# A change to a kernel

A Trainium2 kernel in raw Bass. Each change is traced through the code before it is run; then its result is given, and at the end why.

## The inputs

From the reference program:

~~~python
D_MODEL = 1024
BATCH = 1
SEQ = 256
DEPTH = 2
N_MIXERS = 4
D_FF = 2816
EPS = 1e-6
S5_GROUP = 16
S5_GROUPS = D_MODEL // S5_GROUP
S5_STATE = 64
DT_MIN = 1e-3
DT_MAX = 1e-1
CONV_W = 31
GM_CHUNK = 128
GM_E = 2 * D_MODEL
GM_HEADS = 8
HEAD_DIM = 64
AT_HEADS = D_MODEL // HEAD_DIM
PATTERNS = ((128, 1), (512, 4), (2048, 16))
N_PATTERNS = len(PATTERNS)
BLOCK = 128
NUM_BUCKETS = 32
MAX_DISTANCE = 2048
N_A_LAYERS = DEPTH // 2
N_B_LAYERS = DEPTH - N_A_LAYERS
ALPHA = (2.0 * DEPTH) ** 0.25
BETA = (8.0 * DEPTH) ** -0.25
LN_EPS = 1e-5
NEG_INF = -1e30
RET_HEADS = 4
RET_QK_DIM = D_MODEL // RET_HEADS
RET_V_DIM = 2 * D_MODEL // RET_HEADS
RET_CHUNK = 128
RET_IN = 2 * RET_HEADS * RET_QK_DIM + 2 * RET_HEADS * RET_V_DIM
NSA_HEADS = 16
NSA_GROUPS = 4
NSA_REP = NSA_HEADS // NSA_GROUPS
NSA_HEAD_DIM = D_MODEL // NSA_HEADS
N_BRANCH = 3
CMP_STRIDE = 16
CMP_LEN = 2 * CMP_STRIDE
CMP_HIDDEN = 256
SLC_BLOCK = 64
SLC_TOPK = 16
WINDOW = 512
Q_BLOCK = 128
PEER_HEADS = 8
def setup_inputs(seed=0):
    out = dict(first_inputs(seed))
    for name, value in second_inputs(seed + 1).items():
        if name != "x":
            out[name + "_2"] = value
    return out
def setup_inputs(seed=0):
    import zlib
    import numpy as np
    out = dict(_drawn_inputs(seed))
    spreads = {}
    factors = {'s5_a_re': 200.0,
     's5_b_glu': 8.0,
     'cv_b_in': 6.198,
     'cv_dw_b': 3.854,
     'cv_ln_b': 6.541,
     'cv_b_out': 4.499,
     'ada_b_2': 3.247,
     'kv_ada_b_2': 29.218,
     'cmp_pe_2': 8.0,
     'cmp_b1_2': 64.0,
     's5_a_im': 15.884,
     's5_log_dt': 15.933,
     's5_b_re': 23.762,
     's5_b_im': 24.406,
     's5_c_re': 23.658,
     's5_c_im': 24.693}
    for name, (base, spread) in spreads.items():
        noise = np.random.default_rng([zlib.crc32(name.encode()), seed]).standard_normal(out[name].shape)
        drawn = base * np.exp(spread * noise) if base else spread * noise
        out[name] = jnp.asarray(drawn.astype(out[name].dtype))
    for name, factor in factors.items():
        out[name] = (out[name] * factor).astype(out[name].dtype)
    return out
~~~

## The kernel

This version passes the check below. Parts that the changes do not touch are left out, as marked.

~~~python
from contextlib import ExitStack, contextmanager
import numpy as np
import concourse.bass as bass
from concourse import mybir
ALU = mybir.AluOpType
ACT = mybir.ActivationFunctionType
AX = mybir.AxisListType
F32 = mybir.dt.float32
F32R = mybir.dt.float32r
U32 = mybir.dt.uint32
I32 = mybir.dt.int32
P = 128
D = 1024
KC = D // P
T = 256
TT = T // P
FF = 2816
TILE = 1024
RING = 4
HALVES = 4
HALF = TILE // 2
EPS = 1e-6
# ... lines 23 to 26 left out
ST = D // GH * STATE // P
# ... lines 28 to 30 left out
NH = NG * NR
CS, CL, CHID = 16, 32, 256
NCMP = T // CS - 1
# ... lines 34 to 39 stand in the diff
MOD_AT = 10240
MOD_FFN01, MOD_FFN10, MOD_FFN11 = (0, 5, 14336), (5, 5, 19456), (10, 4, 16384)
COLS = {}
_at = 0
for _name, _n in (("norm_pre", 6 * KC), ("s5_d", KC), ("s5_b_glu", KC), ("cv_b_in", 2 * KC), ("cv_dw", TAPS * KC),
# ... lines 45 to 48 left out
ROWS = {}
for _i, _name in enumerate(["post00", "post01", "post02", "post10", "post11", "post12", "cv_b_out"]
                           + [f"ln_{a}{l}{j}" for l in range(2) for j in range(2) for a in "gb"]):
    ROWS[_name] = _i
class Kernel:
    pass
class Ring:
    def __init__(self, k, total):
        self.k, self.total = k, total
        self.landed = [k.nc.alloc_semaphore(f"landed{j}") for j in range(RING)]
        self.hi_done = k.nc.alloc_semaphore("hi_done")
# ... lines 60 to 66 stand in the diff
        return first
    def part(self, n, half, lo):
        return self.k.parts[:, (2 * n + half) % HALVES, lo, :]
    def raw(self, n, half):
        return self.k.ring[:, n % RING, half * HALF:(half + 1) * HALF]
    def wait_split(self, pe, n, half, i=0):
        pe.wait_ge(self.lo_done, 2 * n + half + 1 + 2 * RING * i)
    def wait_used(self, eng, n, more=0):
        eng.wait_ge(self.used, 2 * n + 2 + 2 * more)
    def split_hi(self, act, n, i=0):
        act.wait_ge(self.landed[n % RING], 16 * (n // RING + 1) + 16 * i)
        for half in range(2):
            if not known(i) or n >= 2:
                act.wait_ge(self.used, 2 * n + half - HALVES + 1 + 2 * RING * i)
            act.activation(self.part(n, half, 0), self.raw(n, half), ACT.Copy).then_inc(self.hi_done, 1)
    def split_lo(self, v, n, i=0):
        for half in range(2):
            v.wait_ge(self.hi_done, 2 * n + half + 1 + 2 * RING * i)
            v.tensor_tensor(self.part(n, half, 1), self.raw(n, half), self.part(n, half, 0).bitcast(F32),
                            ALU.subtract).then_inc(self.lo_done, 1)
    def lo_parts(self, eng, first, begin, end):
        if begin:
            eng.wait_ge(self.lo_done, 2 * (first + begin))
# ... lines 90 to 96 stand in the diff
        end = min(self.total, self.next + RING)
        n = self.issued
        def load(n, i=0):
            if not known(i) or n >= RING:
                sp.wait_ge(self.lo_done, 2 * (n - RING) + 2 + 2 * RING * i)
            sp.dma_start(self.k.ring[:, n % RING, :], self.k.dram["wts"][n + i * RING]).then_inc(self.landed[n % RING], 16)
# ... lines 103 to 105 left out
        turns = (end - n) // RING
        if turns > 1:
            with sp.Fori(0, turns) as i:
                for j in range(RING):
                    load(n + j, i)
            n += turns * RING
        while n < end:
# ... lines 113 to 120 stand in the diff
    k.stages += 1
    sems = {n: nc.alloc_semaphore(f"{n}_{k.stages}") for n in names.split()}
    with nc.Block(no_gpsimd_drain=True) as block:
        yield sems, block
    nc.clear_and_free_semaphores(list(sems.values()))
    nc.all_engine_barrier()
class Steps:
    def __init__(self, eng, sem):
        self.eng, self.sem, self.n = eng, sem, 0
# ... lines 130 to 132 left out
    def wait(self):
        self.eng.wait_ge(self.sem, self.n)
    def link(self, ins):
        self.done(ins)
        self.wait()
def known(v):
    return isinstance(v, int)
# ... lines 140 to 147 left out
        first = full * unroll
    else:
        first = unroll
    for f in range(first, n):
        body(f, f % unroll, f // unroll)
def col(k, name, i):
    at = COLS[name]
    return k.cols[:, at + i:at + i + 1] if known(i) else k.cols[:, bass.ds(i + at, 1)]
def bc(ap, shape):
    return ap.broadcast_to(shape)
def to_columns(k, rms=None, mod=None):
    with stage(k, "squared eps_in rooted scaled normed turned dve hi") as (s, block):
        @block.sync
        def _(sp):
            k.w.stream(sp)
        @block.scalar
        def _(act):
            if rms is not None:
                for tt in range(TT):
                    act.activation(k.tmp[:, tt, :], k.x[:, tt, :], ACT.Square, scale=1.0 / 32,
                                   accum_out=k.stat[:, tt:tt + 1]).then_inc(s["squared"], 1)
                    act.wait_ge(s["eps_in"], tt + 1)
                    act.activation(k.stat[:, 4 + tt:5 + tt], k.stat[:, 2 + tt:3 + tt], ACT.Sqrt).then_inc(s["rooted"], 1)
            for kp in range(4):
                act.wait_ge(s["turned"], kp + 1)
                for kc in (2 * kp, 2 * kp + 1):
                    at = (kc % 2) * T
                    scale = col(k, "norm_pre", rms * KC + kc) if rms is not None else 1.0
                    act.activation(k.hT[:, 0, kc, :], k.ps[:, 4 + kp, at:at + T], ACT.Copy, scale=scale).then_inc(s["hi"], 1)
        @block.gpsimd
        def _(pool):
            if mod is not None:
                pool.wait_ge(s["scaled"], 1)
                pool.tensor_tensor(k.tmp[:, 0, :], k.tmp[:, 0, :], mod[1], ALU.add).then_inc(s["normed"], 1)
# ... lines 182 to 218 left out
        def _(sp):
            k.w.stream(sp)
        @block.tensor
        def _(pe):
            for c2 in range(KC // 2):
                for c in (2 * c2, 2 * c2 + 1):
                    for tt in range(TT):
                        at = (c % 2) * T + tt * P
                        last = pe.transpose(k.ps[:, 4 + c2, at:at + P], src[:, tt, c * P:(c + 1) * P], k.ident[:, :])
                last.then_inc(s["turned"], 1)
        two = lambda ap: ap.rearrange("p (c t) -> p c t", c=2)
        @block.scalar
        def _(act):
            for c2 in range(KC // 2):
                act.wait_ge(s["turned"], c2 + 1)
                act.activation(k.hT[:, 0, 2 * c2:2 * c2 + 2, :], two(k.ps[:, 4 + c2, :]), ACT.Copy).then_inc(s["hi"], 1)
        @block.vector
        def _(v):
            for c2 in range(KC // 2):
                v.wait_ge(s["hi"], c2 + 1)
                v.tensor_tensor(k.hT[:, 1, 2 * c2:2 * c2 + 2, :], two(k.ps[:, 4 + c2, :]),
                                k.hT[:, 0, 2 * c2:2 * c2 + 2, :].bitcast(F32), ALU.subtract)
def split_columns(k, src, n=KC):
    with stage(k, "hi") as (s, block):
        dst = [part(k, p, n, src.shape[2]) for p in range(2)]
        @block.sync
        def _(sp):
            k.w.stream(sp)
        @block.scalar
        def _(act):
            for h in range(2):
                c = slice(h * n // 2, (h + 1) * n // 2)
                act.activation(dst[0][:, c], src[:, c], ACT.Copy).then_inc(s["hi"], 1)
        @block.vector
        def _(v):
            for h in range(2):
                c = slice(h * n // 2, (h + 1) * n // 2)
                v.wait_ge(s["hi"], h + 1)
                v.tensor_tensor(dst[1][:, c], src[:, c], dst[0][:, c].bitcast(F32), ALU.subtract)
# ... lines 258 to 261 left out
        last = pe.matmul(out, a(x), b(y), start=start and x + y == 0, stop=stop and x == 1)
    return last
def residual_rms(k, row, coef, bias_row=None):
    with stage(k, "g_in b_in squared eps_in rooted dve biased") as (s, block):
        @block.sync
        def _(sp):
            sp.dma_start(k.row[:, 0, :], k.dram["rows"][ROWS[row]]).then_inc(s["g_in"], 16)
            if bias_row:
                sp.dma_start(k.row[:, 1, :], k.dram["rows"][ROWS[bias_row]]).then_inc(s["b_in"], 16)
            k.w.stream(sp)
        def y(b):
            if bias_row:
                return k.tmp[:, b // 2, (b % 2) * 512:(b % 2 + 1) * 512]
            return k.ps[:, b, :]
# ... lines 276 to 312 left out
def residual_ln(k, gate, ln_g, ln_b, early=()):
    with stage(k, "g_in b_in rooted eps_in centred gained dve") as (s, block):
        @block.sync
        def _(sp):
            sp.dma_start(k.row[:, 0, :], k.dram["rows"][ROWS[ln_g]]).then_inc(s["g_in"], 16)
            sp.dma_start(k.row[:, 1, :], k.dram["rows"][ROWS[ln_b]]).then_inc(s["b_in"], 16)
            k.w.stream(sp, early)
        @block.scalar
        def _(act):
            for tt in range(TT):
                act.wait_ge(s["eps_in"], tt + 1)
                act.activation(k.stat[:, 34 + tt:35 + tt], k.stat[:, 32 + tt:33 + tt], ACT.Sqrt).then_inc(s["rooted"], 1)
        @block.gpsimd
        def _(pool):
            pool.wait_ge(s["centred"], 1)
            pool.wait_ge(s["g_in"], 16)
            pool.wait_ge(s["b_in"], 16)
            pool.tensor_tensor(k.x[:, 0, :], k.x[:, 0, :], k.row[:, 0, :], ALU.mult).then_inc(s["gained"], 1)
            pool.wait_ge(s["gained"], 1)
            pool.tensor_tensor(k.x[:, 0, :], k.x[:, 0, :], k.row[:, 1, :], ALU.add)
        @block.vector
        def _(v):
            st = Steps(v, s["dve"])
            stats = lambda tt: k.stat[:, 12 * tt:12 * tt + 12]
            mean = lambda tt: k.stat[:, 24 + 2 * tt:25 + 2 * tt]
            def gated(tt):
# ... lines 339 to 349 left out
            def centre(tt):
                v.wait_ge(s["rooted"], tt + 1)
                st.link(v.reciprocal(k.stat[:, 36 + tt:37 + tt], k.stat[:, 34 + tt:35 + tt]))
                v.tensor_scalar(k.x[:, tt, :], k.x[:, tt, :], mean(tt), k.stat[:, 36 + tt:37 + tt],
                                ALU.subtract, ALU.mult).then_inc(s["centred"], 1)
# ... lines 355 to 362 left out
            v.wait_ge(s["g_in"], 16)
            v.wait_ge(s["b_in"], 16)
# ... lines 365 to 371 stand in the diff
            act_first(act)
# ... lines 373 to 392 stand in the diff
def row_product(k, pe, n, out, lhsT, start, stop, i=0):
    for half in range(2):
        k.w.wait_split(pe, n, half, i)
# ... lines 396 to 404 stand in the diff
        @block.tensor
        def _(pe):
# ... lines 407 to 425 stand in the diff
                g, kc = f // KC, f % KC
                if g >= 2 and kc == 0:
                    pe.wait_ge(s["stored"], 4 * (g - 1))
                row_product(k, pe, first + f, lambda tt, half: k.ps[:, 4 * (g % 2) + 2 * tt + half, :],
                            lambda lo, tt: k.hT[:, lo, kc, tt * P:(tt + 1) * P],
                            start and kc == 0, stop and kc == KC - 1)
        def after(act, f):
            if f % KC == KC - 1:
                g = f // KC
                k.w.wait_used(act, first + f)
# ... lines 436 to 442 stand in the diff
        self.k, self.row, self.rows, self.n = k, first_row, rows, KC * rows
        self.acc = [k.big[:, at + D * r:at + D * r + D] for r in range(rows)]
        self.issued = self.summed = 0
    def tile(self, m):
        at = MOD_AT + D * (m % MOD_BUFS)
        return self.k.big[:, at:at + D]
    def load(self, act, s):
# ... lines 450 to 453 left out
        if m % KC == 0:
            act.dma_start(self.acc[m // KC], self.k.dram["mod_bias"][self.row + m // KC]).then_inc(s["mod_bias"], 16)
        if m >= MOD_BUFS:
            act.wait_ge(s["mod_used"], m - MOD_BUFS + 1)
        act.dma_start(self.tile(m), self.k.dram["mod_wts"][self.row * KC + m]).then_inc(s[f"mod_landed{m % MOD_BUFS}"], 16)
    def add(self, v, s):
# ... lines 460 to 463 left out
        kc, acc = m % KC, self.acc[m // KC]
# ... lines 465 to 484 left out
class ModRows:
    def __init__(self, k, parts, kept, banks, s):
        self.k, self.kept, self.banks, self.s = k, kept, banks, s
        self.rows = [(p.row + r, p.acc[r]) for p in parts for r in range(p.rows)]
# ... lines 489 to 509 left out
class HeldUps:
    def __init__(self, k, n, func, dst, bank, s):
        self.k, self.n, self.func, self.dst, self.bank, self.s = k, n, func, dst, bank, s
        self.first = k.w.take(n)
    def tensor(self, pe):
        def item(f, j, i):
# ... lines 516 to 531 left out
def held_downs(k, items, src):
    first = k.w.take(items)
    with stage(k, "gated_hi gated") as (s, block):
        @block.sync
        def _(sp):
            k.w.stream(sp)
        @block.tensor
        def _(pe):
            def item(f, j, i):
                pe.wait_ge(s["gated"], f + 1)
                row_product(k, pe, first + j, lambda tt, half: k.ps[:, 2 * tt + half, :],
                            lambda lo, tt: k.gatedT[:, j % 2, lo, tt * P:(tt + 1) * P], known(f) and f == 0, False, i)
            rounds(pe, items, RING, item)
        @block.scalar
        def _(act):
            def item(f, j, i):
                k.w.split_hi(act, first + j, i)
            rounds(act, items, RING, item)
        @block.vector
        def _(v):
            def item(f, j, i):
                k.w.split_lo(v, first + j, i)
            rounds(v, items, RING, item)
        @block.gpsimd
        def _(pool):
            def item(f, j):
# ... lines 558 to 560 left out
                pool.tensor_tensor(k.gatedT[:, j % 2, 0, :], a, bc(k.iota[:, 0:1], [P, T]), ALU.subtract).then_inc(s["gated_hi"], 1)
                pool.wait_ge(s["gated_hi"], f + 1)
                pool.tensor_tensor(k.gatedT[:, j % 2, 1, :], a, k.gatedT[:, j % 2, 0, :].bitcast(F32),
                                   ALU.subtract).then_inc(s["gated"], 1)
            for f in range(items):
# ... lines 566 to 581 stand in the diff
        def _(pe):
            def up(f, bank, n, i):
# ... lines 584 to 590 stand in the diff
                            lambda lo, tt: k.gatedT[:, buf, lo, tt * P:(tt + 1) * P], start, stop, turns(i))
            def both(g, j, i):
                n = steady + j * per
                up(g + 2, (j + 2) % 4, n, i)
                down(g, j % 2, n + ups, i, start=start and known(g) and g == 0)
            up(0, 0, first, 0)
            up(1, 1, first + ups, 0)
# ... lines 598 to 609 stand in the diff
            post(0, 0)
            for g in range(items - 2):
                post(g + 1, (g + 1) % BODY)
# ... lines 613 to 620 stand in the diff
                post(g + 1, j + 1)
                for u in range(per):
                    split(eng, steady + j * per + u, turns(i))
            rounds(eng, items - 2, BODY, one)
            post(items - 1, items - 1)
# ... lines 626 to 628 left out
        def _(act):
            def item(f, j):
                if known(f) and f == 0:
                    k.w.wait_used(act, first + ups - 1)
                elif known(f) and f == 1:
                    k.w.wait_used(act, first + 2 * ups - 1)
                else:
                    k.w.wait_used(act, steady + ups - 1 - 2 * per, f * per)
                if not known(f) or f >= 2:
# ... lines 638 to 655 stand in the diff
                pool.wait_ge(s["multiplied"], f + 1)
                if not known(f) or f >= 2:
                    k.w.wait_used(pool, steady + per - 1 - 2 * per, f * per)
                pool.tensor_tensor(k.gatedT[:, j % 2, 0, :], k.acted[:, j % 2, :], bc(k.iota[:, 0:1], [P, T]),
                                   ALU.subtract).then_inc(s["gated_hi"], 1)
                pool.wait_ge(s["gated_hi"], f + 1)
                pool.tensor_tensor(k.gatedT[:, j % 2, 1, :], k.acted[:, j % 2, :], k.gatedT[:, j % 2, 0, :].bitcast(F32),
                                   ALU.subtract).then_inc(s["gated"], 1)
# ... lines 664 to 673 stand in the diff
    return k.big[:, 26624:26624 + 40 * ST].rearrange("p (n s) -> p n s", s=ST)
class ScanTables:
    sems = "bc_in dt_exp mag_exp red sines zeroed table"
    def __init__(self, k):
        big = k.big
# ... lines 679 to 689 left out
    def scalar(self, act, n, s):
        par = self.par
        if n == 0:
            for m, dst in enumerate(self.bc_in):
                act.dma_start(dst, self.k.dram["s5_bc"][m]).then_inc(s["bc_in"], 16)
# ... lines 695 to 709 left out
    def work(self, v, s):
        k, par, cosT, sinT, prod, bx, cx = self.k, self.par, self.cosT, self.sinT, self.prod, self.bx, self.cx
        st = Steps(v, s["table"])
        q = lambda n: par[:, n, :]
        tt = lambda o, a, b, op: st.link(v.tensor_tensor(q(o), q(a), q(b), op))
# ... lines 715 to 774 left out
        for n in range(8):
# ... lines 776 to 779 left out
            for r in range(many):
                rows = slice(r * ST // many, (r + 1) * ST // many)
                cb, sb = (bc(q(a)[:, rows].unsqueeze(2), [P, ST // many, m]) for a in (pc, psn))
# ... lines 783 to 813 left out
def s5(k):
    big = k.big
    uT = big[:, 0:2048].rearrange("p (c t) -> p c t", c=KC)
# ... lines 817 to 824 left out
    at, bt, zin = (big[:, 22528 + 512 * n:23040 + 512 * n] for n in range(3))
    z2 = [k.tmp[:, 0, 512 * n:512 * n + 512] for n in range(2)]
# ... lines 827 to 834 stand in the diff
            k.w.stream(sp)
        @block.tensor
        def _(pe):
            for n in range(2):
                for c in range(KC):
                    last = pe.transpose(k.ps[:, 2 * n + c // 4, (c % 4) * P:(c % 4 + 1) * P],
                                        bx[n][:, 4 * c:4 * c + 4, :].rearrange("p s h -> p (s h)"), k.ident[:, :])
                last.then_inc(s["turned"], 1)
        @block.vector
        def _(v):
            for n in range(2):
                v.wait_ge(s["turned"], n + 1)
                v.tensor_copy(bT[n], k.ps[:, 2 * n:2 * n + 2, :].rearrange("p b (c m) -> p (b c) m", m=P))
    with stage(k, "bu_ready bu_read dve zed by_cos by_sin back_re back_im y_ready y_read gel") as (s, block):
        @block.sync
        def _(sp):
            k.w.stream(sp)
        @block.tensor
        def _(pe):
            def bu(t):
                c, j = t // 4, t % 4
                rows = slice(32 * j, 32 * j + 32)
# ... lines 857 to 881 left out
        def _(v):
# ... lines 883 to 890 left out
            for t in range(ST):
                v.wait_ge(s["bu_ready"], t + 1)
                cb, sb = (bc(x[:, t, :].unsqueeze(1), [P, 2, T]) for x in (cosT, sinT))
# ... lines 894 to 915 left out
        def _(pool):
            for t in range(ST):
# ... lines 918 to 928 left out
                pool.tensor_tensor(st2[u][:, 0:T], ga[u][:, 0:T], gb[u][:, T:2 * T], ALU.subtract).then_inc(s["back_re"], 1)
                pool.tensor_tensor(st2[u][:, T:2 * T], ga[u][:, T:2 * T], gb[u][:, 0:T], ALU.add).then_inc(s["back_im"], 1)
        @block.scalar
        def _(act):
            for c in range(KC):
                act.wait_ge(s["y_ready"], 4 * c + 4)
                act.activation(yT[:, c, :], uT[:, c, :], ACT.Copy, scale=col(k, "s5_d", c)).then_inc(s["gel"], 1)
                act.wait_ge(s["gel"], c + 1)
                act.activation(cy[:, c, :], k.ps[:, c % 2, 0:T], ACT.Copy).then_inc(s["y_read"], 1)
    with stage(k, "sum") as (s, block):
        @block.vector
        def _(v):
            v.tensor_tensor(yT, yT, cy, ALU.add).then_inc(s["sum"], 1)
        @block.scalar
        def _(act):
            act.wait_ge(s["sum"], 1)
            act.activation(yT, yT, ACT.Gelu_apprx_tanh)
    split_columns(k, yT)
    project_columns(k, KC, lambda act, f, ps: act.activation(uT[:, f, :], ps, ACT.Sigmoid, bias=col(k, "s5_b_glu", f)))
    with stage(k, "gated") as (s, block):
        @block.vector
# ... lines 950 to 957 stand in the diff
    L = PAD + T
    a = big[:, 0:2048].rearrange("p (c t) -> p c t", c=KC)
    g = big[:, 2048:4096].rearrange("p (c t) -> p c t", c=KC)
    zp = big[:, 4096:4096 + KC * L].rearrange("p (c t) -> p c t", c=KC)
    z = big[:, 8192:10240].rearrange("p (c t) -> p c t", c=KC)
    sq = big[:, 10240:12288].rearrange("p (c t) -> p c t", c=KC)
# ... lines 964 to 973 stand in the diff
        def _(sp):
            k.w.stream(sp)
        @block.vector
        def _(v):
# ... lines 978 to 991 left out
            mean = bc(k.ps[:, 4, 0:T].unsqueeze(1), [P, KC, T])
            v.tensor_tensor(z, z, mean, ALU.subtract).then_inc(s["centred"], 1)
# ... lines 994 to 997 left out
            v.wait_ge(s["rooted"], 1)
# ... lines 999 to 1012 left out
        def _(act):
            mod.scalar(act)
            act.wait_ge(s["dve"], 4)
            act.activation(sd, sd, ACT.Sqrt).then_inc(s["rooted"], 1)
            act.wait_ge(s["normed"], 1)
# ... lines 1018 to 1025 stand in the diff
    big = k.big
    view = lambda at, c, n: big[:, at:at + c * n].rearrange("p (c t) -> p c t", c=c)
    raw = view(0, 16, T)
# ... lines 1029 to 1034 left out
    half = view(22528, 8, T)
    prob = view(24576, 2, 384)
    to_columns(k, mod=(mod_row(k, 1), mod_row(k, 0)))
# ... lines 1038 to 1045 left out
    with stage(k, "dve scored decayed summed eps_in rooted done_ scaled " + MOD_SEMS) as (s, block):
        mod = ModRows(k, mods, k.tmp[0:1, 0, :], (6,), s)
        @block.sync
        def _(sp):
            k.w.stream(sp)
        @block.vector
        def _(v):
# ... lines 1053 to 1057 left out
            cb, sb = (bc(rope[:, n, :].unsqueeze(1), [P, 8, T]) for n in range(2))
# ... lines 1059 to 1094 left out
        def _(act):
            mod.scalar(act)
            for h in range(RH):
                act.wait_ge(s["eps_in"], h + 1)
                act.activation(k.stat[:, 34:36], k.stat[:, 32:34], ACT.Sqrt).then_inc(s["rooted"], 1)
# ... lines 1100 to 1128 left out
        project_rows(k, start=h == 0, stop=h == 1)
    residual_ln(k, mod_row(k, 2), "ln_g00", "ln_b00")
def peer(k, layer, sc, sh):
    big = k.big
# ... lines 1133 to 1146 left out
    W = big.rearrange("p (i t) -> p i t", i=PK)
# ... lines 1148 to 1150 left out
    to_columns(k, mod=(sc, sh))
# ... lines 1152 to 1154 left out
        beside = HeldUps(k, HELD, func, W[:, PK - HELD:, :], 6, s)
        @block.sync
        def _(sp):
            k.w.stream(sp)
        @block.gpsimd
        def _(pool):
            beside.lo_parts(pool, 0, HELD_POOL)
# ... lines 1162 to 1245 left out
    groups = T // 4
# ... lines 1247 to 1254 left out
        def _(sp):
            k.w.stream(sp)
# ... lines 1257 to 1331 left out
    big = k.big
# ... lines 1333 to 1340 left out
    to_columns(k, mod=(mod(1), mod(0)))
# ... lines 1342 to 1347 left out
    first = k.w.take(4)
    with stage(k, "blocked") as (s, block):
        @block.sync
        def _(sp):
            k.w.stream(sp)
# ... lines 1353 to 1369 left out
        def _(v):
            for c in range(2):
                for m in range(16):
                    v.tensor_scalar(blk[:, c, m, :].rearrange("p (g n) -> p g n", g=NG),
                                    kvs[:, 4 * c:4 * c + 4, 2 * m:2 * m + CS * (NCMP - 1) + 1:CS],
                                    col(k, "cmp_pe", 16 * c + m), None, ALU.add).then_inc(s["blocked"], 1)
    split_columns(k, blk.rearrange("p c m n -> p (c m) n"), 32)
    first = k.w.take(8)
# ... lines 1378 to 1380 left out
        def _(sp):
            sp.dma_start(w2k, k.dram["cmp_w2k"]).then_inc(s["w2_in"], 16)
            sp.dma_start(w2v, k.dram["cmp_w2v"]).then_inc(s["w2_in"], 16)
            k.w.stream(sp)
# ... lines 1385 to 1443 left out
def nsa(k):
    big = k.big
# ... lines 1446 to 1458 left out
    to_columns(k, mod=(mod_row(k, 1), mod_row(k, 0)))
    project_columns(k, KC, lambda act, f, ps: act.activation(qT[:, f, :], ps, ACT.Copy, scale=float(HD) ** -0.5),
                    [(mask, k.dram["mask"]), (cmask, k.dram["cmask"])])
    first = k.w.take(1)
    with stage(k, "") as (s, block):
        @block.sync
        def _(sp):
            k.w.stream(sp)
# ... lines 1467 to 1481 left out
    for qt in range(TT):
# ... lines 1483 to 1488 left out
            def _(sp):
                k.w.stream(sp)
# ... lines 1491 to 1525 left out
            def _(act):
                act.wait_ge(s["maxed"], 1)
                act.activation(cs[:, :, 0:NCMP], cs[:, :, 0:NCMP], ACT.Exp).then_inc(s["exped"], 1)
        with stage(k, "scored dve minned exped weighed turned back summed stored") as (s, block):
            @block.sync
            def _(sp):
                k.w.stream(sp)
# ... lines 1533 to 1597 left out
            def _(act):
                for h in range(NH + 5):
                    if h < NH:
# ... lines 1601 to 1603 left out
                        for b in range(2):
                            act.activation(pr[:, h % 2, b * nk:(b + 1) * nk], sm[:, h % 2, b * nk:(b + 1) * nk], ACT.Exp,
                                           bias=small[:, h % 2, 2 + b:3 + b],
                                           accum_out=small[:, h % 2, 4 + b:5 + b]).then_inc(s["exped"], 1)
# ... lines 1608 to 1612 left out
                    if h >= 5 and h % 2 == 1:
                        act.wait_ge(s["summed"], h - 3)
                        act.activation(oT[:, (h - 5) // 2, qs], k.ps[:, ((h - 5) // 2) % 2, 0:P], ACT.Copy).then_inc(s["stored"], 1)
# ... lines 1616 to 1618 left out
def build(nc, dram, out, total):
    with ExitStack() as ctx:
        def sb(name, shape, dt=F32):
            return ctx.enter_context(nc.sbuf_tensor(name, shape, dt))
        k = Kernel()
        k.nc, k.stages, k.dram = nc, 0, dram
        k.ring = sb("ring", [P, RING, TILE])
        k.x = sb("x", [P, TT, D])
        k.hT = sb("hT", [P, 2, KC, T], F32R)
        k.parts = sb("parts", [P, HALVES, 2, HALF], F32R)
        k.tmp = sb("tmp", [P, TT, D])
        k.big_t = sb("big", [P, PK * T])
        k.big = k.big_t[:, :]
        k.g2 = sb("g2", [P, D])
        k.cols = sb("cols", [P, NCOLS])
        k.ident = sb("ident", [P, P])
        k.iota = sb("iota", [P, P])
        k.acted = sb("acted", [P, 2, T])
        k.gatedT = sb("gatedT", [P, 2, 2, T], F32R)
        k.pickT = sb("pickT", [P, 3, T])
# ... lines 1639 to 1644 stand in the diff
        k.mod_rows = nc.dram_tensor("mod_rows", (14, D), F32).ap()
        k.kT = k.big[:, 16384:18432].rearrange("p (c t) -> p c t", c=8)
        k.val = k.big[:, 15360:16384].rearrange("p (c n) -> p c n", c=TT)
        k.kcT = k.big[:, 15104:15164]
        k.vc = k.big[:, 14848:15104]
        with stage(k, "in_ par_in") as (s, block):
            @block.scalar
            def _(act):
                par = s5_par(k)
                for n in (A_RE, A_IM, DT):
                    act.dma_start(par[:, n, :], dram["s5_par"][n]).then_inc(s["par_in"], 16)
                act.wait_ge(s["in_"], 64)
                act.activation(k.c_act[:, :], k.cols[:, COLS["c"]:COLS["c"] + KC], ACT.Silu)
                act.wait_ge(s["par_in"], 48)
# ... lines 1659 to 1664 stand in the diff
                sp.dma_start(k.cols[:, :], k.dram["cols_in"]).then_inc(s["in_"], 16)
                sp.dma_start(k.ident[:, :], k.dram["ident_in"]).then_inc(s["in_"], 16)
                sp.dma_start(k.iota[:, :], k.dram["iota_in"]).then_inc(s["in_"], 16)
                k.w.stream(sp)
                sp.wait_ge(s["in_"], 64)
        def mod_dst(j):
# ... lines 1671 to 1680 stand in the diff
            lambda: (peer(k, 1, mod_row(k, 4), mod_row(k, 3)), residual_ln(k, k.g2, "ln_g11", "ln_b11")),
        ]
# ... lines 1683 to 1686 left out
            def _(sp):
                sp.dma_start(out.rearrange("(a p) n -> p a n", p=P), k.x[:, :, :]).then_inc(s["out_done"], 16)
                sp.wait_ge(s["out_done"], 16)
# ... lines 1690 to 1700 left out
def lay_out(a):
# ... lines 1702 to 1743 left out
    parts = [cols(a["norm_pre"]), cols(a["s5_d"]), cols(a["s5_b_glu"]), cols(a["cv_b_in"]), cols(a["cv_dw"]),
             cols(a["cv_dw_b"]), cols(a["cv_ln_g"]), cols(a["cv_ln_b"]), cols(a["c_2"]), cols(a["cmp_b1_2"]),
             cols(a["cmp_pe_2"])]
    rows = [a["norm_post"].reshape(6, D), a["cv_b_out"].reshape(1, D)]
# ... lines 1748 to 1750 left out
    rows = np.concatenate(rows)
# ... lines 1752 to 1785 left out
    dram = {n: nc.dram_tensor(n, v.shape, mybir.dt.from_np(v.dtype), kind="ExternalInput").ap() for n, v in arrays.items()}
# ... lines 1787 to 1797 left out
~~~

## The check

Each version is built for the chip and then run in the instruction-level simulator with its race detector on. The run must end, and the outputs must be finite and agree with the reference within bounds. A version can fail by a data race, a semaphore race, a deadlock, NaN or inf, wrong values, a read of memory that it has not written, or a refusal by the build. The simulator fills memory that was never written with NaN and refuses most reads of bytes that still belong to an earlier tile.

## Change 1, to the kernel above

~~~diff
--- before.py
+++ after.py
@@ -34,6 +34,7 @@
 PH, PK, PTOP = 8, 128, 16
 ON_VECTOR, ON_GPSIMD, ON_SCALAR = (0, 1), (2,), (3,)
 HELD = 40
+WARM = 0
 HELD_POOL = 36
 HELD_EXP = 28
 MOD_BUFS = 4
@@ -60,7 +61,7 @@
         self.lo_done = k.nc.alloc_semaphore("lo_done")
         self.used = k.nc.alloc_semaphore("used")
         self.early = k.nc.alloc_semaphore("early")
-        self.issued = self.next = self.n_early = 0
+        self.issued = self.next = self.n_early = self.split_to = 0
     def take(self, n):
         first = self.next
         self.next += n
@@ -90,7 +91,7 @@
         def tile(f, j, i):
             self.split_lo(eng, first + begin + j, i)
         rounds(eng, end - begin, RING, tile)
-    def stream(self, sp, early=()):
+    def stream(self, sp, early=(), late=()):
         for dst, src in early:
             sp.dma_start(dst, src).then_inc(self.early, 16)
             self.n_early += 16
@@ -113,8 +114,13 @@
             load(n)
             n += 1
         self.issued = end
-        if early:
+        for dst, src in late:
+            sp.dma_start(dst, src).then_inc(self.early, 16)
+            self.n_early += 16
+        if early or late:
             sp.wait_ge(self.early, self.n_early)
+    def split_before(self, first):
+        return max(0, self.split_to - first)
 @contextmanager
 def stage(k, names):
     nc = k.nc
@@ -365,7 +371,103 @@
             v.wait_ge(s["centred"], 2)
             st.link(v.tensor_tensor(k.x[:, 1, :], k.x[:, 1, :], k.row[:, 0, :], ALU.mult))
             v.tensor_tensor(k.x[:, 1, :], k.x[:, 1, :], k.row[:, 1, :], ALU.add)
-def splitting(k, block, first, n, after=None, act_first=None):
+def row_at(k, n):
+    return k.big[:, 1024 * n:1024 * n + 1024]
+def row_loads(k, *names):
+    return [(row_at(k, n), k.dram["rows"][ROWS[name]]) for n, name in enumerate(names)]
+class Entry:
+    sems = "e_biased e_gained e_squared e_rooted e_updated e_normed e_turned e_hi e_lo e_dve"
+    def __init__(self, k, pre, post=False, coef=1.0, bias=False):
+        self.k, self.pre, self.post, self.coef, self.bias = k, pre, post, coef, bias
+    def enter(self, s, block, first):
+        k, post, pre = self.k, self.post, self.pre
+        mean_y, mean_x, root_y, root_x, inv_y, inv_x = (lambda tt, at=at: k.stat[:, at + tt:at + tt + 1]
+                                                        for at in (0, 2, 4, 6, 8, 10))
+        y = lambda tt: k.tmp[:, tt, :] if self.bias else k.ps[:, 2 * tt:2 * tt + 2, :].rearrange("p b n -> p (b n)")
+        junk = k.ps[:, 4:6, :].rearrange("p b n -> p (b n)")
+        yg = lambda tt: k.big[:, 2048 + 1024 * tt:3072 + 1024 * tt]
+        bank = (0, 1, 2, 2, 3, 3, 7, 7)
+        turned = lambda kc: k.ps[:, bank[kc], (kc % 2) * T:(kc % 2) * T + T]
+        banks = lambda kc: len(set(bank[:kc + 1]))
+        of_bank = lambda kc: kc + 1 if kc < 2 else kc // 2 * 2 + 2
+        @block.scalar
+        def _(act):
+            n = 0
+            def root(out, mean, src, scale, eps):
+                nonlocal n
+                act.activation(junk, src, ACT.Square, scale=1.0 / 32, accum_out=mean).then_inc(s["e_squared"], 1)
+                n += 1
+                act.wait_ge(s["e_squared"], n)
+                act.activation(out, mean, ACT.Sqrt, scale=scale, bias=eps).then_inc(s["e_rooted"], 1)
+            if post:
+                for tt in range(TT):
+                    if self.bias:
+                        act.wait_ge(s["e_biased"], 2 * tt + 2)
+                    elif tt == 1:
+                        act.wait_ge(s["e_gained"], 2)
+                    root(root_y(tt), mean_y(tt), y(tt), 1.0 / self.coef ** 2, k.eps[:, 0:1] if self.coef == 1 else k.eps[:, 1:2])
+            for tt in range(TT):
+                if post:
+                    act.wait_ge(s["e_updated"], tt + 1)
+                root(root_x(tt), mean_x(tt), k.x[:, tt, :], 1.0, k.eps[:, 0:1])
+            k.w.split_hi(act, first + 1)
+            for kc in range(KC):
+                act.wait_ge(s["e_turned"], banks(kc))
+                act.activation(k.hT[:, 0, kc, :], turned(kc), ACT.Copy, scale=col(k, "norm_pre", pre * KC + kc)).then_inc(s["e_hi"], 1)
+        @block.vector
+        def _(v):
+            st = Steps(v, s["e_dve"])
+            rooted = 0
+            half = lambda ap, h: ap[:, h * HALF:(h + 1) * HALF]
+            def gain(tt, h):
+                src = half(k.tmp[:, tt, :], h) if self.bias else k.ps[:, 2 * tt + h, :]
+                v.tensor_tensor(half(yg(tt), h), src, half(row_at(k, 0), h), ALU.mult).then_inc(s["e_gained"], 1)
+            def update(tt):
+                v.wait_ge(s["e_rooted"], tt + 1)
+                st.link(v.reciprocal(inv_y(tt), root_y(tt)))
+                v.scalar_tensor_tensor(k.x[:, tt, :], yg(tt), inv_y(tt), k.x[:, tt, :], ALU.mult,
+                                       ALU.add).then_inc(s["e_updated"], 1)
+            if post:
+                if self.bias:
+                    for tt in range(TT):
+                        for h in range(2):
+                            v.tensor_tensor(half(k.tmp[:, tt, :], h), k.ps[:, 2 * tt + h, :], half(row_at(k, 1), h),
+                                            ALU.add).then_inc(s["e_biased"], 1)
+                    v.wait_ge(s["e_biased"], 2 * TT)
+                gain(1, 0)
+                gain(1, 1)
+                v.wait_ge(s["e_squared"], 1)
+                gain(0, 0)
+                gain(0, 1)
+                v.wait_ge(s["e_gained"], 4)
+                update(0)
+                update(1)
+                rooted = TT
+                v.wait_ge(s["e_updated"], TT)
+            for tt in range(TT):
+                v.wait_ge(s["e_rooted"], rooted + tt + 1)
+                st.link(v.reciprocal(inv_x(tt), root_x(tt)))
+                v.tensor_scalar(k.tmp[:, tt, :], k.x[:, tt, :], inv_x(tt), None, ALU.mult).then_inc(s["e_normed"], 1)
+            for kc in range(KC):
+                v.wait_ge(s["e_hi"], of_bank(kc))
+                v.scalar_tensor_tensor(k.hT[:, 1, kc, :], turned(kc), col(k, "norm_pre", pre * KC + kc),
+                                       k.hT[:, 0, kc, :].bitcast(F32), ALU.mult, ALU.subtract).then_inc(s["e_lo"], 1)
+        @block.tensor
+        def _(pe):
+            warm(k, pe, WARM if post else 0, 6)
+            for tt in range(TT):
+                pe.wait_ge(s["e_normed"], tt + 1)
+                for kc in range(KC):
+                    last = pe.transpose(turned(kc)[:, tt * P:(tt + 1) * P], k.tmp[:, tt, kc * P:(kc + 1) * P], k.ident[:, :])
+                    if tt == TT - 1 and of_bank(kc) == kc + 1:
+                        last.then_inc(s["e_turned"], 1)
+def warm(k, pe, n, bank):
+    for j in range(n):
+        pe.matmul(k.ps[:, bank + j % 2, :], k.parts[:, 0, 0, 0:P], k.parts[:, 0, 0, :], start=True, stop=True)
+def splitting(k, block, first, n, after=None, act_first=None, entry=None, ahead=0):
+    done = k.w.split_before(first)
+    done_hi = max(done, 2) if entry else done
+    k.w.split_to = first + n + ahead
     @block.scalar
     def _(act):
         if act_first:
@@ -373,20 +475,32 @@
         for f in range(n):
             if after and f >= 2:
                 after(act, f - 2)
-            k.w.split_hi(act, first + f)
+            if f >= done_hi:
+                k.w.split_hi(act, first + f)
+        if ahead:
+            k.w.split_hi(act, first + n)
         if after:
             for f in range(max(n - 2, 0), n):
                 after(act, f)
+        if ahead:
+            load_root_table(k, act)
     @block.vector
     def _(v):
         def tile(f, j, i):
-            k.w.split_lo(v, first + j, i)
+            if not known(f) or f >= done:
+                k.w.split_lo(v, first + j, i)
         rounds(v, n, RING, tile)
-def column_product(k, pe, n, out, i=0):
+        if ahead:
+            k.w.split_lo(v, first + n)
+def load_root_table(k, act):
+    act.activation(k.stat[:, 39:40], k.eps[:, 0:1], ACT.Sqrt)
+def column_product(k, pe, n, out, i=0, columns=None):
     for half in range(2):
         k.w.wait_split(pe, n, half, i)
         for q in range(KC // 2):
             kc = half * (KC // 2) + q
+            if columns:
+                pe.wait_ge(columns, kc + 1)
             last = products(pe, out, lambda lo: k.w.part(n, half, lo)[:, q * P:(q + 1) * P],
                             lambda lo: k.hT[:, lo, kc, :], start=kc == 0, stop=kc == KC - 1)
         last.then_inc(k.w.used, 1)
@@ -396,9 +510,11 @@
         for tt in range(TT):
             last = products(pe, out(tt, half), lambda lo: lhsT(lo, tt), lambda lo: k.w.part(n, half, lo), start, stop)
         last.then_inc(k.w.used, 1)
-def project_columns(k, n, evacuate, early=()):
+def project_columns(k, n, evacuate, early=(), entry=None):
     first = k.w.take(n)
-    with stage(k, "stored") as (s, block):
+    with stage(k, "stored " + (entry.sems if entry else "")) as (s, block):
+        if entry:
+            entry.enter(s, block, first)
         @block.sync
         def _(sp):
             k.w.stream(sp, early)
@@ -407,19 +523,20 @@
             def tile(f, j, i):
                 if not known(f) or f >= 4:
                     pe.wait_ge(s["stored"], f - 3)
-                column_product(k, pe, first + j, k.ps[:, 4 + j % 4, 0:T], i)
+                column_product(k, pe, first + j, k.ps[:, 4 + j % 4, 0:T], i,
+                               s["e_lo"] if entry and known(f) and f == 0 else None)
             rounds(pe, n, RING, tile)
         def after(act, f):
             k.w.wait_used(act, first + f)
             evacuate(act, f, k.ps[:, 4 + f % 4, 0:T]).then_inc(s["stored"], 1)
-        splitting(k, block, first, n, after)
-def project_rows(k, groups=1, evacuate=None, start=True, stop=True):
+        splitting(k, block, first, n, after, entry=entry)
+def project_rows(k, groups=1, evacuate=None, start=True, stop=True, ahead=0, late=()):
     n = KC * groups
     first = k.w.take(n)
     with stage(k, "stored") as (s, block):
         @block.sync
         def _(sp):
-            k.w.stream(sp)
+            k.w.stream(sp, (), late)
         @block.tensor
         def _(pe):
             for f in range(n):
@@ -436,7 +553,7 @@
                 for tt in range(TT):
                     for half in range(2):
                         evacuate(act, g, tt, half, k.ps[:, 4 * (g % 2) + 2 * tt + half, :]).then_inc(s["stored"], 1)
-        splitting(k, block, first, n, after if evacuate else None)
+        splitting(k, block, first, n, after if evacuate else None, ahead=ahead)
 class ModAccumulation:
     sems = "mod_bias mod_used mod_landed0 mod_landed1 mod_landed2 mod_landed3"
     def __init__(self, k, first_row, rows, at):
@@ -566,16 +683,22 @@
                 item(f, f % 2)
 def mod_loads(k, dst, first, n):
     return [(dst(j), bc(k.mod_rows[first + j:first + j + 1, :], [P, D])) for j in range(n)]
-def gated_mlp(k, items, ups, func, factor, early=(), start=True, beside=None):
+def gated_mlp(k, items, ups, func, factor, early=(), start=True, beside=None, entry=None, ahead=0, late=()):
     per = ups + 1
     n_tiles = per * items
     first = k.w.take(n_tiles)
     steady = first + 2 * ups
     BODY = 4
-    with stage(k, "activated multiplied gated_hi gated " + (beside.sems if beside else "")) as (s, block):
+    done = k.w.split_before(first)
+    done_hi = max(done, 2) if entry else done
+    k.w.split_to = first + n_tiles + ahead
+    names = ["activated multiplied gated_hi gated"] + [x.sems for x in (beside, entry) if x]
+    with stage(k, " ".join(names)) as (s, block):
+        if entry:
+            entry.enter(s, block, first)
         @block.sync
         def _(sp):
-            k.w.stream(sp, early)
+            k.w.stream(sp, early, late)
         def turns(i):
             return i * (BODY * per // RING)
         @block.tensor
@@ -584,7 +707,8 @@
                 if not known(f) or f >= 4:
                     pe.wait_ge(s["multiplied"], f - 3)
                 for u in range(ups):
-                    column_product(k, pe, n + u, k.ps[:, 4 + bank, u * T:(u + 1) * T], turns(i))
+                    column_product(k, pe, n + u, k.ps[:, 4 + bank, u * T:(u + 1) * T], turns(i),
+                                   s["e_lo"] if entry and known(f) and f == 0 and u == 0 else None)
             def down(f, buf, n, i, start=False, stop=False):
                 pe.wait_ge(s["gated"], f + 1)
                 row_product(k, pe, n, lambda tt, half: k.ps[:, 2 * tt + half, :],
@@ -598,12 +722,13 @@
             rounds(pe, items - 2, BODY, both)
             for f in (items - 2, items - 1):
                 down(f, f % 2, first + n_tiles - items + f, 0, stop=f == items - 1)
-        def splits_beside(eng, split, post, work):
+        def splits_beside(eng, split, post, work, done):
             at = 0
             def some(n):
                 nonlocal at
                 for _ in range(n):
-                    split(eng, first + at, 0)
+                    if at >= done:
+                        split(eng, first + at, 0)
                     work(eng, at, s)
                     at += 1
             some(2 * ups)
@@ -613,8 +738,8 @@
                 some(per)
             post(items - 1, (items - 1) % BODY)
             some(2)
-        def splits(eng, split, post):
-            for n in range(2 * ups):
+        def splits(eng, split, post, done):
+            for n in range(done, 2 * ups):
                 split(eng, first + n, 0)
             post(0, 0)
             def one(g, j, i):
@@ -638,18 +763,23 @@
                     act.wait_ge(s["gated"], f - 1)
                 act.activation(k.acted[:, j % 2, :], k.ps[:, 4 + j % 4, 0:T], func).then_inc(s["activated"], 1)
             if beside:
-                splits_beside(act, k.w.split_hi, item, beside.scalar)
+                splits_beside(act, k.w.split_hi, item, beside.scalar, done_hi)
             else:
-                splits(act, k.w.split_hi, item)
+                splits(act, k.w.split_hi, item, done_hi)
+            if ahead:
+                k.w.split_hi(act, first + n_tiles)
+                load_root_table(k, act)
         @block.vector
         def _(v):
             def item(f, j):
                 v.wait_ge(s["activated"], f + 1)
                 v.tensor_tensor(k.acted[:, j % 2, :], k.acted[:, j % 2, :], factor(f, j % 4), ALU.mult).then_inc(s["multiplied"], 1)
             if beside:
-                splits_beside(v, k.w.split_lo, item, beside.vector)
+                splits_beside(v, k.w.split_lo, item, beside.vector, done)
             else:
-                splits(v, k.w.split_lo, item)
+                splits(v, k.w.split_lo, item, done)
+            if ahead:
+                k.w.split_lo(v, first + n_tiles)
         @block.gpsimd
         def _(pool):
             def item(f, j, i):
@@ -664,10 +794,9 @@
             if beside:
                 beside.gpsimd(pool, s)
             rounds(pool, items, BODY, item)
-def ffn(k, i, j, early=(), beside=None):
-    to_columns(k, rms=3 * i + 2 * j)
-    gated_mlp(k, FF // P, 2, ACT.Silu, lambda f, b: k.ps[:, 4 + b, T:2 * T], early, beside=beside)
-    residual_rms(k, f"post{i}{2 * j}", 0.5)
+def ffn(k, i, j, entry, early=(), beside=None, ahead=1):
+    gated_mlp(k, FF // P, 2, ACT.Silu, lambda f, b: k.ps[:, 4 + b, T:2 * T], early, beside=beside, entry=entry, ahead=ahead,
+              late=row_loads(k, f"post{i}{2 * j}") if ahead else ())
 (A_RE, A_IM, DT, S5_MAG, TH, RED, KQ, SINH, COS, SIN, AB_RE, AB_IM, NR_, DEN, T0, T1, T2, T3, F_RE, F_IM) = range(20)
 POW = 20
 def s5_par(k):
@@ -827,8 +956,7 @@
     st2 = [k.tmp[:, 1, 512 * n:512 * n + 512] for n in range(2)]
     ga = [k.g2[:, 0:512], k.g2[:, 512:1024]]
     gb = [big[:, 24064:24576], k.acted[:, :, :].rearrange("p b t -> p (b t)")]
-    to_columns(k, rms=1)
-    project_columns(k, KC, lambda act, f, ps: act.activation(uT[:, f, :], ps, ACT.Copy))
+    project_columns(k, KC, lambda act, f, ps: act.activation(uT[:, f, :], ps, ACT.Copy), entry=Entry(k, 1, True, 0.5))
     with stage(k, "turned") as (s, block):
         @block.sync
         def _(sp):
@@ -950,8 +1078,7 @@
         def _(v):
             v.tensor_tensor(yT, yT, uT, ALU.mult).then_inc(s["gated"], 1)
     split_columns(k, yT)
-    project_rows(k)
-    residual_rms(k, "post01", 1.0)
+    project_rows(k, ahead=1, late=row_loads(k, "post01"))
 def conv(k, mods):
     big = k.big
     PAD = TAPS - 1
@@ -964,10 +1091,10 @@
     mean_w = big[:, 12288:12416]
     sd = big[:, 12416:12672]
     rstd = big[:, 12672:12928]
-    to_columns(k, rms=4)
     both = big[:, 0:4096].rearrange("p (c t) -> p c t", c=2 * KC)
     project_columns(k, 2 * KC, lambda act, f, ps: act.activation(
-        both[:, f, :], ps, ACT.Identity if f < KC else ACT.Sigmoid, bias=col(k, "cv_b_in", f)))
+        both[:, f, :], ps, ACT.Identity if f < KC else ACT.Sigmoid, bias=col(k, "cv_b_in", f)),
+                    entry=Entry(k, 4, True, 0.5))
     with stage(k, "dve tap mean_in centred squared_ var_in rooted normed " + MOD_SEMS) as (s, block):
         mod = ModRows(k, mods, k.g2[0:1, :], (6, 2), s)
         @block.sync
@@ -1018,8 +1145,7 @@
             for f in range(KC):
                 act.activation(sq[:, f, :], z[:, f, :], ACT.Silu, scale=col(k, "cv_ln_g", f), bias=col(k, "cv_ln_b", f))
     split_columns(k, sq)
-    project_rows(k)
-    residual_rms(k, "post11", 1.0, bias_row="cv_b_out")
+    project_rows(k, ahead=1, late=row_loads(k, "post11", "cv_b_out"))
 def mod_row(k, j):
     return k.big[:, 26624 + 1024 * j:27648 + 1024 * j]
 def retention(k, mods):
@@ -1639,6 +1765,7 @@
         k.stat = sb("stat", [P, 40])
         k.c_act = sb("c_act", [P, KC])
         k.ones = sb("ones", [P, 1])
+        k.eps = sb("eps", [P, 2])
         k.ps = ctx.enter_context(nc.psum_tensor("ps", [P, 8, 512], F32))
         k.row = k.big[:, 24576:26624].rearrange("p (a n) -> p a n", a=2)
         k.w = Ring(k, total)
@@ -1659,6 +1786,8 @@
             @block.vector
             def _(v):
                 v.memset(k.ones[:, :], 1.0)
+                v.memset(k.eps[:, 0:1], EPS)
+                v.memset(k.eps[:, 1:2], 4 * EPS)
             @block.sync
             def _(sp):
                 sp.dma_start(k.x[:, :, :], k.dram["x_in"].rearrange("(a p) n -> p a n", p=P)).then_inc(s["in_"], 16)
@@ -1671,10 +1800,11 @@
             return k.g2[:, :] if j == 5 else mod_row(k, j)
         mods = [ModAccumulation(k, *rows) for rows in (MOD_FFN01, MOD_FFN10, MOD_FFN11)]
         steps = [
-            lambda: ffn(k, 0, 0, beside=ScanTables(k)), lambda: s5(k), lambda: ffn(k, 0, 1, beside=mods[0]),
-            lambda: ffn(k, 1, 0, beside=mods[1]), lambda: conv(k, mods[:2]),
-            lambda: ffn(k, 1, 1, mod_loads(k, mod_dst, 0, 6), beside=mods[2]),
-            lambda: retention(k, mods[2:]),
+            lambda: ffn(k, 0, 0, Entry(k, 0), beside=ScanTables(k)), lambda: s5(k),
+            lambda: ffn(k, 0, 1, Entry(k, 2, True), beside=mods[0]),
+            lambda: ffn(k, 1, 0, Entry(k, 3, True, 0.5), beside=mods[1]), lambda: conv(k, mods[:2]),
+            lambda: ffn(k, 1, 1, Entry(k, 5, True, bias=True), mod_loads(k, mod_dst, 0, 6), beside=mods[2], ahead=0),
+            lambda: (residual_rms(k, "post12", 0.5), retention(k, mods[2:])),
             lambda: (peer(k, 0, mod_row(k, 4), mod_row(k, 3)),
                      residual_ln(k, k.g2, "ln_g01", "ln_b01", mod_loads(k, lambda j: mod_row(k, j), 6, 2))),
             lambda: (shared_kv(k, mod_loads(k, mod_dst, 8, 6)), nsa(k)),
~~~

### Trace

**1. Hunks in order.**
- `WARM = 0`; Ring gains `split_to`, `split_before` and `late` loads on `early`.
- New `Entry`: uses `stat` 0..11, banks 0-5 and 7, `hT`, `tmp`, `x`, `big` 0..4095 and the e_ semaphores.
- `warm`. `splitting` gains `entry`, `ahead`, `done` and `done_hi`. `load_root_table` writes `stat` 39.
- `column_product` can wait on `e_lo`.
- `project_columns`, `project_rows` and `gated_mlp` take entry/ahead/late.
- `ffn`, `s5` and `conv` drop `to_columns` and `residual_rms`.
- `k.eps` is allocated and memset; the steps are rewritten.

**2. New constants.** `k.eps` is written by `v.memset(k.eps[:, 0:1], EPS)` and its pair in the first stage. `nc.all_engine_barrier()` ends that stage before `Entry` reads them. `WARM = 0` gives `range(0)`, so `warm` issues no matmul and reads no unwritten `parts`. Both close. `eps` adds 8 bytes per partition.

**3. Entry banks in the first stage (pre=0, post=False).** The tuple `bank = (0,1,2,2,3,3,7,7)` gives `banks(kc)` = 1,2,3,3,4,4,5,5. On tt=1 the PE increments where `of_bank(kc) == kc + 1`. `of_bank` is 1,2,4,4,6,6,8,8, so increments fall at kc 0,1,3,5,7, five in all.
Scalar reads bank 2 only at `e_turned >= 3`, after both halves of bank 2 are transposed. Vector reads bank 2 only at `e_hi >= 4`, when Scalar has completed kc 2 and 3. Bank 7 needs `e_hi >= 8`. No two engines share a bank here. The scratch `junk` is banks 4-5. It is finished before `e_rooted`, which precedes `e_normed`, the transposes and `e_lo`, and so the first product in bank 4. This closes.

**4. Which instructions split tile 0?** The first step is `ffn(k, 0, 0, Entry(k, 0), beside=ScanTables(k))`. `take` has not been called before it, so `first` = 0. `split_to` was initialised to 0. Hence `done = max(0, 0 - 0)` = 0 and `done_hi = max(0, 2)` = 2.

Entry's Scalar body has one call, `k.w.split_hi(act, first + 1)`, tile 1. The beside path is `splits_beside(act, k.w.split_hi, item, beside.scalar, done_hi)`, with `if at >= done: split(...)`. At 0 and 1 nothing is issued; at 2 it is `split_hi(2)`. Vector gets `done` = 0 and issues `split_lo(0)`, `split_lo(1)` and so on.

Does the opening stage split tile 0? Its changed region shows only memsets, DMAs and `k.w.stream(sp)`. The left-out parts are unchanged, and the old `gated_mlp` split tile 0 itself from `range(2 * ups)`. An earlier hidden split would have doubled it. So tile 0 has no `split_hi`.

**5. Following tile 0.** `split_hi(1)` waits `landed[1] >= 16`. With a known i and n<2 it skips the `used` wait. It writes `parts` slots 2 and 3, and raises `hi_done` to 1, then 2.

Vector `split_lo(0)`, half 0, waits `hi_done >= 1`, which tile 1 now meets. It then executes `tensor_tensor(part(0,0,1), raw(0,0), part(0,0,0)...)`. Two things to check:
- `raw(0,0)` is `ring[:, 0, 0:512]`, written by the DMA that increments `landed[0]`. The only wait on `landed[n % RING]` stands in `split_hi`, and for n=0 it is gone. The stage-end barrier adds no visible wait for that DMA; Sync waits only `in_ >= 64`. The Trainium skill (DMA: Bandwidth & Descriptors) states that completion is not FIFO per issuing engine and that only the full count, not a partial one, means a DMA's data landed. So this read of slot 0 has no wait on its own `landed[0]` before it: perhaps an unordered write and read.
- `part(0,0,0)` is `parts[:, 0, 0, :]`. Nothing has written it, so the subtraction reads unwritten memory.

**6. Later trips.** The hi count stays two short. `split_lo(1)`, half 0, waits `hi_done >= 3`, met only by `split_hi(2)`. That one waits `used >= 1`, which the PE gives after tile 0 half 0, since `lo_done >= 1` already holds. The machinery therefore moves with a one-tile lag.

A middle trip: `split_lo(3)` waits 7 and 8, given by `split_hi(4)`. That follows Scalar's `post(0)`, whose `used` wait for tile 1 is met by lo of tile 1. No stall yet.

The last trip: n_tiles = 66, ahead = 1, so tiles 0..66. Scalar supplies hi for 66 of the 67, making `hi_done` 132. `split_lo(66)` needs 133 and 134, which never come. A hang would end this stage if the run got that far.

**7. Other entries.** After an ahead=1 stage, `split_to = first + n + 1`. The next `first` is the old first + n, so `done` = 1, `done_hi` = 2, and Entry supplies tile first+1. That pairing is complete for s5, ffn(0,1), ffn(1,0), conv and ffn(1,1). `split_before` clamps at 0 for the others, and stages without an entry have `done_hi = done`. Only the opening ffn lacks the ahead split.

**8. Late rows.** `late=row_loads(...)` fills `big` 0..1023 or 0..2047. Sync waits `early` before the stage ends, and Entry reads `row_at` in the next stage. For `project_rows` after s5 or conv, what stood in that part of `big` (`uT` or `a`) was last read in an earlier stage, so the overlap of `big` closes. The ScanTables layout inside `big` during the first ffn is partly left out and is not guessed at.

**9. Weighing.** The first Vector instruction on tile 0 lacks two things at once: a wait on `landed[0]`, and a written hi part. The hang comes after them in the same stage. The `landed[0]` wait is missing on every schedule, and a race detector is expected to name it at that access. The unwritten operand is the close alternative, then the starved `hi_done` wait. The forecast is a failure in the first ffn, most likely reported as a data race on `ring` slot 0.

Verdict before the run: it fails with a data race (chance of passing: 4 in 100).

### Result

The version read memory that it had not written, or went out of bounds.

~~~text
RuntimeError: Attempt to read data for sbuf tensor parts (id: 9) accessed memory that's uninitialized
~~~

## Trying a fix

Step 4 found this fault: the opening `ffn` has `done` 0 and `done_hi` 2, while `Entry` issues only `split_hi(act, first + 1)`. Step 5 names the unwritten operand, `part(0,0,0)` of `parts`. The hi split of tile 0 must return where no earlier stage made it.

~~~diff
--- before.py
+++ after.py
@@ -411,4 +411,6 @@
                     act.wait_ge(s["e_updated"], tt + 1)
                 root(root_x(tt), mean_x(tt), k.x[:, tt, :], 1.0, k.eps[:, 0:1])
+            if not post:
+                k.w.split_hi(act, first)
             k.w.split_hi(act, first + 1)
             for kc in range(KC):
~~~

Only the opening entry has `post` False, so only it gains `split_hi(0)`. That call waits for `landed[0]` and raises `hi_done` to 2 before tile 1 makes it 4. Tiles 0 to 66 are then each split once, and the last wait for 134 is met. Entries with `post` keep their tile from the stage before. The main remaining risk is an overlap of the late row in `big` 0..1023 with left-out `ScanTables` views, or another fault hidden until now. Chance of passing: 77 in 100.

The patched version passed the check.

The pass confirms that an added `split_hi` for tile 0 in the opening `Entry` is enough for the check; no chip run of the patched version was made. The patch cures the fault and adds no wait elsewhere. It gives up no part of the change. It rests on `post` being False exactly where no earlier stage split the tile, which holds for every printed `Entry`. The feared overlap in `big` did not show.

## Why change 1 failed

The rule is the checker's: a `tensor_tensor` may not read memory that was never written. The code decides who writes. Before the change, the opening stage's own `some(2 * ups)` in `splits_beside` issued the hi splits of tiles 0 to 3, and with that of tile 0 the wait on `landed[0]`.

A chip would be harmed: tile 0 would be built from leftover bytes, and by the code's semaphore counts the stage would then hang. No chip run was made.

The trace in hindsight. Steps 4 and 5 found the cause, including the unwritten operand. Step 4 cites the wrong line for the old split of tile 0: this stage has `beside`, so the split came from `some(2 * ups)` in `splits_beside`, not from `range(2 * ups)` in `splits`; the conclusion stands. Step 9 went wrong: "a race detector is expected to name it at that access". The missing `landed[0]` wait is real in the code, but the check reported no race on `ring` slot 0; it was ranked above the unwritten operand without any ground. No printed line writes tile 0's hi part, so the same `tensor_tensor` would read unwritten memory on every schedule, and the check lists that as its own failure.

Step 6 is also false. It says there is "No stall yet" and puts the hang at `split_lo(66)`. In `splits_beside`, Scalar runs `some(2 * ups)`, `post(0, 0)`, then `post(g + 1, (g + 1) % BODY)` before `some(per)`. Item 1 waits for `used` of tile 3, value 8. That needs `split_lo(3)`, hence `hi_done` 8, but Scalar has supplied only 6. `split_hi(4)` stands behind that wait, so the hang would come there (not run).

The patched version does not have this shortfall.

To carry over. When a change lets an earlier stage do the first part of a loop's work, run the skip counts for the first stage, which has no predecessor, and check that each skipped tile is issued somewhere. A counting semaphore can be met by another tile's increments, so also check that the operand itself was written.
